# A change to a kernel

A Trainium2 kernel in raw Bass for eight cores. Each change is traced through the code before it is run; then its result is given, and at the end why.

## The inputs

From the reference program:

~~~python
D_MODEL = 1024
BATCH = 1
SEQ = 512
DEPTH = 2
GRID_W = 64
CTX_LEN = 256
N_MIXERS = 4
MIX_CONV = 0
MIX_POOL = 1
MIX_MLA = 2
MIX_CHUNK = 3
BRANCH = D_MODEL
EPS = 1e-6
CONV_WIDTH = 31
POOL_WINDOWS = (2, 4, 8, 16)
POOL_GROUP = BRANCH // len(POOL_WINDOWS)
MLA_HEADS = D_MODEL // 128
MLA_NOPE = 128
MLA_ROPE = 64
MLA_V = 128
MLA_Q_RANK = 3 * D_MODEL // 8
MLA_KV_RANK = D_MODEL // 4
MLA_KVC = MLA_KV_RANK + MLA_ROPE
MLA_SCALE = (MLA_NOPE + MLA_ROPE) ** -0.5
ROPE_THETA = 10000.0
Q_BLOCK = 128
CHUNK = 128
CHUNK_GROUPS = 8
CHUNK_GC = BRANCH // CHUNK_GROUPS
DEPTH_2 = 1
SB_HEADS = 16
SB_HEAD_DIM = 64
SB_WIDTH = SB_HEADS * SB_HEAD_DIM
RET_HEADS = 4
RET_QK_DIM = 256
RET_V_DIM = 2 * RET_QK_DIM
RET_QK_WIDTH = RET_HEADS * RET_QK_DIM
RET_V_WIDTH = RET_HEADS * RET_V_DIM
N_BRANCH = 2
BLOCK = 128
D_FF = -(-8 * D_MODEL // (3 * 256)) * 256
ROPE_BASE = 10000.0
N_MOD = 6
IN_WIDTH = 3 * SB_WIDTH + 2 * RET_QK_WIDTH + 2 * RET_V_WIDTH + N_BRANCH * D_MODEL
def setup_inputs(seed=0):
    out = dict(first_inputs(seed))
    for name, value in second_inputs(seed + 1).items():
        if name != "x":
            out[name + "_2"] = value
    return out
def setup_inputs(seed=0):
    import zlib
    import numpy as np
    out = dict(_drawn_inputs(seed))
    spreads = {}
    factors = {'norm_g': 3.2,
     'b_mod': 5.792,
     'cv_db': 8.0,
     'cv_ln_g': 7.122,
     'cv_ln_b': 8.0,
     'pl_scale': 5.311,
     'g_norm1_2': 13.561,
     'b_branch_2': 62.926,
     'g_norm2_2': 13.07,
     'g_final_2': 8.145}
    for name, (base, spread) in spreads.items():
        noise = np.random.default_rng([zlib.crc32(name.encode()), seed]).standard_normal(out[name].shape)
        drawn = base * np.exp(spread * noise) if base else spread * noise
        out[name] = jnp.asarray(drawn.astype(out[name].dtype))
    for name, factor in factors.items():
        out[name] = (out[name] * factor).astype(out[name].dtype)
    return out
~~~

## The kernel

This version passes the check below. Parts that the changes do not touch are left out, as marked.

~~~python
from contextlib import ExitStack
import numpy as np
import concourse.bass as bass
from concourse import mybir
P = 128
N_CORES = 8
D = 1024
T = 512
OWN = T // N_CORES
KB = D // P
TB = T // P
TILE_W = 256
CONV_W = 31
PAD = CONV_W // 2
PE_TAPS = (6, 6, 6, 6)
# ... lines 16 to 20 left out
FFB = D_FF // P
# ... lines 22 to 31 left out
N_CONV = 0
N_CONV_OUT = N_CONV + 12
N_POOL = N_CONV_OUT + 4
N_GRP = N_POOL + 8
# ... lines 36 to 45 stand in the diff
                  ("split", 2 * g + 4), ("sv", g + 1), fill[2 * g + 1], ("scores", g + 1)]
    items += [("rope",), ("split", 9), ("rk", 0), ("after", 3), ("rq", 0), ("attend", 3), ("gates", "br")]
    items += [("split", 10), ("rk", 1), ("rq", 1), ("ret_scores", 0), ("split", 11), ("rk", 2), ("rg", 2), ("ret_scores", 1)]
    items += [("rk", 3), ("rg", 3), ("ret_scores", 2), ("turn_h", 0), ("ret_scores", 3), ("turn_h", 1), ("mix_h", 0), ("turn_h", 2),
              ("mix_h", 1), ("turn_h", 3), ("mix_h", 2), ("mix_h", 3)]
    items += [("rv", 0), ("gates", "rg"), ("rv", 1), ("head_squares", 0), ("rv", 2), ("head_squares", 1), ("head_norm", 0),
              ("rv", 3), ("head_squares", 2), ("head_norm", 1), ("psb", 0), ("head_squares", 3), ("head_norm", 2),
              ("psb", 1), ("head_norm", 3)]
    items += [("pret", u, i) for i in range(2) for u in range(2)] + [("drain",)]
    items += [("out", 0), ("out", 1), ("drain",), ("norm2",)]
    items += [("ff", j) for j in range(FFB // 2)]
    items += [("ffo", u, i) for i in range(3) for u in range(2)] + [("drain",), ("final",)]
# ... lines 58 to 63 left out
WIDE_TILE = [TILE_NO[item] for item in WIDE_NO]
# ... lines 65 to 68 left out
    return item[0] not in PARTS or item[2] == 0
def is_last(item):
    return item[0] not in PARTS or item[2] == PARTS[item[0]] - 1
# ... lines 72 to 84 left out
def own_blocks(item, part):
    kb = FFB - 2 * KB if item[0] == "ffo" and is_last(item) else KB
# ... lines 87 to 112 left out
MOD_G = 512
N_MOD_GROUPS = 12 * D // MOD_G
MOD_CHUNKS = 4
N_CHUNKS = MOD_CHUNKS * N_MOD_GROUPS
FIRST_GROUPS = 4
# ... lines 118 to 126 stand in the diff
PAD_W = 2 * PAD_C + 1
COLS = {}
_at = 0
for _name, _n in (("norm_g", 16), ("b_mod", 48), ("b_ada", 48), ("cv_db", 8), ("cv_ln_g", 8),
                  ("cv_ln_b", 8), ("pl_scale", 8), ("g_norm1", 8), ("g_norm2", 8), ("g_final", 8),
                  ("b_branch", 16), ("c", 8), ("c_2", 8), ("dw", 8 * CONV_W)):
    COLS[_name] = _at
    _at += _n
N_COLS = _at
# ... lines 136 to 142 left out
def build_program(nc, w_stream, mod_stream, x_in, cols_in, const_in, rope_in, own_in, decay_in, out):
    with ExitStack() as ctx:
        base = 16512
        def place(name, at, n, dt):
            assert at + 4 * n <= 229344 - base, (name, at + 4 * n)
            return nc.alloc_sbuf_tensor_at(name, [P, n], dt, offset=base + at)
        def blocks(t, w):
            return t[:, :].rearrange("p (b w) -> p b w", w=w)
        def sem(name):
            return ctx.enter_context(nc.semaphore(name))
        K = 1024
# ... lines 154 to 157 left out
        h_hi = blocks(place("h_hi", 48 * K, 4096, F32R), T)
        h_lo = blocks(place("h_lo", 64 * K, 4096, F32R), T)
        x_sb = blocks(place("x_sb", 80 * K, 4096, F32), T)
        rs = place("rs", 96 * K, 512, F32)
        cols = place("cols", 98 * K, N_COLS, F32)
        at = (98 * K + 4 * N_COLS + 31) // 32 * 32
        mods = place("mods", at, 96, F32)
        gp = place("gp", at + 4 * 96, 8, F32)
        at = at + 4 * 120
        mean_m = place("mean_m", at, P, F32)
        pool_edge = place("pool_edge", at + 512, 64, F32)
        eye_r = place("eye_r", at + 768, P, F32R)
        ntri_r = place("ntri_r", at + 1280, P, F32R)
        none_r = place("none_r", at + 1792, P, F32R)
        eps_c = place("eps_c", at + 2336, 1, F32)
        var = at + 2368
        g_hi = blocks(place("g_hi", var, 4096, F32R), T)
# ... lines 175 to 183 stand in the diff
        gs_flat = place("gs_sb", v1 + 16 * K, 4096, F32)
        gs_sb = blocks(gs_flat, T)
        first_chunk = [t[:, :].rearrange("p (s k c) -> p s k c", s=4, k=2) for t in (y_flat, gs_flat)]
        sa = blocks(place("sa", v1 + 32 * K, 2048, F32), T)
        sq = blocks(place("sq", v1 + 40 * K, 2048, F32), T)
# ... lines 189 to 210 left out
        gates = blocks(place("gates", var + 16 * K, 2 * KB * OWN, F32), OWN)
# ... lines 212 to 226 left out
        rope = blocks(place("rope", v, 1024, F32), T)
# ... lines 228 to 244 left out
        at_ps = ctx.enter_context(nc.psum_tensor("at_ps", [P, 4, T], F32))
# ... lines 246 to 251 left out
        o_ps = at_ps[:, 2, 0:TILE_W].rearrange("p (m c) -> p m c", m=2)
        hk_banks = [[ps[:, 0, r, :] for r in range(2)], [at_ps[:, r, :] for r in range(2)]]
        cols_in_s, x_in_s, const_in_s, own_in_s = sem("cols_loaded"), sem("x_loaded"), sem("consts_loaded"), sem("own_consts_loaded")
        w_landed = [sem(f"w_landed_{i}") for i in range(RAW_SLOTS)]
        first_in = [sem(f"first_chunk_loaded_{i}") for i in range(FIRST_RING)]
        chunk_in = [sem(f"mod_chunk_loaded_{i}") for i in range(CHUNK_RING)]
# ... lines 258 to 264 stand in the diff
        x_updated = sem("x_updated")
        sq_ready, sq_used, sq_added, root_ready, rs_ready = sem("sq_ready"), sem("sq_used"), sem("sq_added"), sem("root_ready"), sem("rs_ready")
        t_ready, h_hi_ready, h_lo_ready = sem("t_ready"), sem("h_hi_ready"), sem("h_lo_ready")
# ... lines 268 to 277 left out
        y_copied, y_turned, y_taken = sem("y_copied"), sem("y_turned"), sem("y_taken")
# ... lines 279 to 338 left out
        def _(sp):
            sp.dma_start(cols[:, :], cols_in).then_inc(cols_in_s, 16)
            sp.dma_start(x_sb, x_in).then_inc(x_in_s, 16)
            sp.dma_start(c_stage[:, :], const_in).then_inc(const_in_s, 16)
            for c in range(N_FIRST):
# ... lines 344 to 346 left out
                if c >= FIRST_RING:
                    sp.wait_ge(mod_read, c - FIRST_RING + 1)
                sp.dma_start(first_slot(c), mod_stream[c // MOD_CHUNKS, c % MOD_CHUNKS]).then_inc(first_in[c % FIRST_RING], 16)
            sp.dma_start(own_const[:, :], own_in).then_inc(own_in_s, 16)
            for n in range(2, N_TILES):
                slot, floats = raw_slot(n), tile_floats(n)
                if RAW_BEFORE[n] is not None:
                    raw_free(sp, RAW_BEFORE[n])
                else:
                    sp.wait_ge(*slot_opens[slot])
# ... lines 357 to 371 stand in the diff
                nc.tensor.matmul(out_ap, a_hi, b_hi, start=start, stop=False, skip_group_check=True)
                nc.tensor.matmul(out_ap, a_hi, b_lo, start=False, stop=False, skip_group_check=True)
                last = nc.tensor.matmul(out_ap, a_lo, b_hi, start=False, stop=stop, skip_group_check=True)
                if inc is not None:
                    last.then_inc(inc, 1)
# ... lines 377 to 379 left out
            def tile(n, slot, src_hi, src_lo, before_block=None, ks=range(KB), first=True, last=True, finish=True,
                     quarter=None, half_done=None):
                split_ready(n)
                if before_block is None:
                    steps = [(m, k) for m in range(2) for k in ks]
                else:
                    steps = [(m, k) for k in ks for m in range(2)]
                for i, (m, k) in enumerate(steps):
                    if before_block is not None and m == 0:
                        before_block(k)
                    if quarter is not None and i and i % 4 == 0:
                        quarter()
                    c = slice(P * m, P * m + P)
                    inc = (tile_done if m else half_done) if finish and k == ks[-1] else None
                    three(ps[:, slot, m, :], w_hi[:, slot, k, c], w_lo[:, slot, k, c], src_hi[:, k, :], src_lo[:, k, :],
                          first and k == ks[0], last and k == ks[-1], inc)
                if quarter is not None:
                    quarter(True)
            def h_block(fill):
                return lambda k: pe.wait_ge(h_lo_ready, 8 * fill + k + 1)
            def last_stats(u):
# ... lines 401 to 403 left out
                for k in (6, 7):
                    pe.wait_ge(sq_ready, 8 * u + k + 1)
                    nc.tensor.matmul(at_ps[:, 0, :], mean_m[:, :], sq[:, k % SQ_RING, :], start=False,
                                     stop=(k == 7), skip_group_check=True).then_inc(sq_used, 1)
            def norm_stat(u, k):
# ... lines 409 to 411 left out
                nc.tensor.matmul(at_ps[:, STAT_BANK[u], :], mean_m[:, :], sq[:, k % SQ_RING, :], start=(k == 0),
                                 stop=(k == KB - 1), skip_group_check=True).then_inc(sq_used, 1)
            def mod_step(c):
                g, q = c // MOD_CHUNKS, c % MOD_CHUNKS
                i = set_of(g)
                first, n = MOD_SETS[i]
                if c < N_FIRST:
                    chunk = first_slot(c)
                    pe.wait_ge(first_in[c % FIRST_RING], 16 * (c // FIRST_RING) + 16)
                else:
                    slot, use = (c - N_FIRST) % CHUNK_RING, (c - N_FIRST) // CHUNK_RING
                    chunk = mod_chunk[:, slot]
                    pe.wait_ge(chunk_in[slot], 16 * use + 16)
                begin, end = g == first and q == 0, g == first + n - 1 and q == MOD_CHUNKS - 1
                if begin:
                    pe.wait_ge(mods_ready, i)
                at = PAD_C - (g - first)
# ... lines 429 to 437 stand in the diff
                pe.wait_ge(mod_copied, i + 1)
                nc.tensor.matmul(set_ps(n), eye_r[:, :].bitcast(F32), set_cols(cols[:, COLS["b_mod"]:COLS["b_mod"] + 96], first, n),
                                 start=True, stop=False, skip_group_check=True)
                for s in range(2):
# ... lines 442 to 451 stand in the diff
                    mod_turn(i)
                    mod_at[1] = i + 1
                    return
                mod_step(c)
                mod_at[0] = c + 1
                if last and (c + 1) % MOD_CHUNKS:
                    mod_step(c + 1)
# ... lines 459 to 465 stand in the diff
            for k in range(KB):
                norm_stat(0, k)
            def first_mods(q):
                for c in range(MOD_CHUNKS * q, MOD_CHUNKS * q + MOD_CHUNKS):
                    mod_step(c)
                mod_turn(q)
            def first_tile(n, q):
                tile(N_CONV + n, n, h_hi, h_lo, h_block(0), ks=range(2 * q, 2 * q + 2), first=(q == 0), last=(q == 3), finish=(q == 3))
            pe.wait_ge(csil_done, 2)
# ... lines 475 to 480 left out
            def conv_taps(j):
# ... lines 482 to 485 left out
                for m in range(2):
                    for i in range(PE_TAPS[j]):
                        t = CONV_W - PE_TAPS[j] + i
                        last = nc.tensor.matmul(at_ps[:, 1 + m, :], diag[:, diag_at[j % 2] + PE_TAPS[j] * m + i, :],
                                                ypad[:, m, t:t + T], start=(i == 0), stop=(i == PE_TAPS[j] - 1),
                                                skip_group_check=True)
                    last.then_inc(pe_taps_done, 1)
            def conv_sums(ks):
                for k in ks:
                    pe.wait_ge(conv_step, CONV_BEFORE[k // 2 + 1] - 1 + k % 2)
                    nc.tensor.matmul(at_ps[:, 0, :], mean_m[:, :], y_sb[:, k, :], start=(k == 0), stop=(k == KB - 1),
                                     skip_group_check=True).then_inc(conv_summed, 1)
# ... lines 498 to 508 left out
            def square_quarter(last=False):
                mod_quarter(last)
                if squared[0] < KB:
                    for k in range(squared[0], squared[0] + SQ_RING):
                        norm_stat(1, k)
                    squared[0] += SQ_RING
            tile(N_CONV + 11, 1, h_hi, h_lo, quarter=square_quarter)
# ... lines 516 to 530 stand in the diff
                        c = slice(P * m, P * m + P)
                        three(out_ap, w_hi[:, 0, 2 * g + k, c], w_lo[:, 0, 2 * g + k, c], g_hi[:, 2 * g + k, :],
                              g_lo[:, 2 * g + k, :], k == 0, k == 1,
                              (tile_done if g == 3 and m == 1 else grp_done) if k == 1 else None)
# ... lines 535 to 542 stand in the diff
                last.then_inc(y_turned, 1)
            def own_item(item, src, src0, ready):
                bank, before = UNIT_BANK[unit_of(item)], UNIT_BEFORE[unit_of(item)]
                if is_first(item) and before is not None:
                    pe.wait_ge(y_copied, before + 1)
                for part in range(2):
# ... lines 549 to 551 left out
                    for kk in range(blocks_here):
                        k = OWN_KB * part + kk
                        if ready is not None:
                            came, count, step = ready
                            if k % step == 0:
                                pe.wait_ge(came, count + (src0 + k) // step + 1)
                        first = is_first(item) and k == 0
                        final = is_last(item) and part == 1 and kk == blocks_here - 1
                        for ab in range(2):
                            r = slice(OWN * ab, OWN * ab + OWN)
                            last = nc.tensor.matmul(own_ps[bank][r, :], src[:, src0 + k, :],
                                                    raw_own[raw_slot(n)][:, kk, TILE_W * ab:TILE_W * ab + TILE_W],
                                                    start=first, stop=final, skip_group_check=True)
                    last.then_inc(tile_done, 1)
# ... lines 566 to 596 left out
            def pick_h():
                pe.wait_ge(pick_ready, N_CORES)
                for i, part in enumerate((h_hi, h_lo)):
                    for c in range(N_CORES):
                        last = nc.tensor.matmul(at_ps[:, 0, :].rearrange("p (k t) -> p k t", t=OWN), pick[:, c, :],
                                                part[:, :, OWN * c:OWN * c + OWN], start=i == 0 and c == 0,
                                                stop=i == 1 and c == N_CORES - 1, skip_group_check=True)
                last.then_inc(h_picked, 1)
            def scores(g):
# ... lines 606 to 608 left out
                pe.wait_ge(y_taken, UNIT_NO[("sq", g // 2)] + 1)
                pe.wait_ge(*((a_exp, g) if g else (h_own_ready, 1)))
                for j in range(TB):
# ... lines 612 to 615 left out
                    last = nc.tensor.matmul(z_ps[:, j, :].rearrange("p (h t) -> p h t", t=OWN), eye_r[:, :],
                                            over(mask_r[:, j, :], 4), start=False, stop=False, skip_group_check=True)
                last.then_inc(z_done, 1)
            def subtract_after(g):
                pe.wait_ge(sp_split, g + 1)
                for part in (sp_hi, sp_lo):
                    for j in range(TB):
                        for j2 in range(j, TB):
                            last = nc.tensor.matmul(z_ps[:, j, :], (ntri_r if j2 == j else none_r)[:, :], part[:, j2, :],
                                                    start=False, stop=False, skip_group_check=True)
                last.then_inc(after_done, 1)
            def attend(g):
# ... lines 628 to 632 left out
                for p in range(2):
                    c = slice(P * p, P * p + P)
                    for j in range(TB):
                        last = nc.tensor.matmul(o_ps[:, p, :], sbv[:, j, c], att[:, j, c], start=p == 0 and j == 0,
                                                stop=p == 1 and j == TB - 1, skip_group_check=True)
                last.then_inc(o_done, 1)
            def ret_scores(h):
# ... lines 640 to 645 left out
                for j in range(TB):
                    for c in range(2):
                        k = slice(P * j, P * j + P)
                        last = nc.tensor.matmul(at_ps[:, h % 2, OWN * j:OWN * j + OWN], rk[h % 2][:, c, k], rq[:, h, c, :],
                                                start=j == 0 and c == 0, stop=j == TB - 1 and c == 1, skip_group_check=True)
                last.then_inc(s_done, 1)
            def turn_h(q):
# ... lines 653 to 659 left out
                for r in range(2):
                    bank = hk_banks[q % 2][r]
                    for i in range(4):
                        tb, c = 2 * r + i // 2, i % 2
                        for part in (h_hi, h_lo):
                            last = nc.tensor.matmul(bank[:, P * i:P * i + P], part[:, 2 * q + c, P * tb:P * tb + P], eye_r[:, :],
                                                    start=i == 0 and part is h_hi, stop=i == 3 and part is h_lo, skip_group_check=True)
                    last.then_inc(hk_turned, 1)
            def mix_h(q):
# ... lines 669 to 675 left out
                for i in range(2):
                    c = slice(P * i, P * i + P)
                    for j in range(TB):
                        last = nc.tensor.matmul(at_ps[:, 2, TILE_W * i:TILE_W * i + TILE_W], hk[q % 2][:, j, c],
                                                s_own[:, j, :, :].rearrange("p h t -> p (h t)"), start=i == 0 and j == 0,
                                                stop=i == 1 and j == TB - 1, skip_group_check=True)
                last.then_inc(mix_done, 1)
            def head_norm(h):
# ... lines 684 to 686 left out
                for k in range(4):
                    last = nc.tensor.matmul(at_ps[:, h % 2, 0:OWN], mean_m[:, :], head_sq[:, k, :], start=k == 0, stop=k == 3,
                                            skip_group_check=True)
                last.then_inc(head_stat, 1)
            def own_norm(i):
                if i:
                    pe.wait_ge(xo_root, i)
                for k in range(KB):
                    if k % 4 == 0:
                        pe.wait_ge(xo_sq, 2 * i + k // 4 + 1)
                    last = nc.tensor.matmul(at_ps[:, 2, 0:OWN], mean_m[:, :], t_own[:, k, :], start=k == 0, stop=k == KB - 1,
                                            skip_group_check=True)
                last.then_inc(xo_stat, 1)
# ... lines 700 to 718 left out
            for item in PLAN:
# ... lines 720 to 723 left out
                elif kind not in STEPS:
                    src, src0, ready = own_source(kind, item)
                    if ready is not None:
                        pe.wait_ge(*ready)
                    own_item(item, src, src0, ARRIVAL.get(kind) if item[1] == 0 else None)
                    flush()
                    pending = UNIT_NO[unit_of(item)] if is_last(item) else None
# ... lines 731 to 736 stand in the diff
                        subtract_after(item[1])
                    elif kind == "attend":
                        attend(item[1])
                    elif kind == "ret_scores":
                        ret_scores(item[1])
                    elif kind == "turn_h":
# ... lines 743 to 749 left out
                    elif kind == "drain":
# ... lines 751 to 753 left out
        def _(act):
            def split(n, slot):
                act.wait_ge(w_landed[slot], (n - slot) * 8 + 16)
                nc.scalar.activation(w_hi[:, slot], w_raw[:, slot], ACT.Copy).then_inc(w_hi_done, 1)
            def done(n):
                act.wait_ge(tile_done, n + 1)
            def squares(u, k, src):
# ... lines 761 to 766 left out
                nc.scalar.activation(sq[:, k % SQ_RING, :], src, ACT.Square).then_inc(sq_ready, 1)
            def log_table():
                nc.scalar.preload_act_table_set("natural_log_exp_and_others")
            def inverse_root(u):
                log_table()
                act.wait_ge(sq_used, 8 * u + 8 if u < 2 else 16 + 2 * (u - 1))
                nc.scalar.activation(rs[:, :], at_ps[:, STAT_BANK[u], :], ACT.Ln, bias=eps_c[:, 0:1]).then_inc(root_ready, 1)
                act.wait_ge(root_ready, u + 1)
                nc.scalar.activation(rs[:, :], rs[:, :], ACT.Exp, scale=-0.5).then_inc(rs_ready, 1)
            def norm_hi(u, n_free, ks=range(KB)):
# ... lines 777 to 780 left out
                for k in ks:
                    act.wait_ge(t_ready, 8 * idx + k + 1)
                    c = mod_col(r, part, k)
                    nc.scalar.activation(h_hi[:, k, :], sa[:, k % 4, :], ACT.Identity,
                                         bias=mods[:, c:c + 1]).then_inc(h_hi_ready, 1)
            def update_steps(n0, u):
# ... lines 787 to 804 stand in the diff
                first, n = MOD_SETS[i]
                act.wait_ge(mod_summed, i + 1)
# ... lines 807 to 814 stand in the diff
                squares(0, k, x_sb[:, k, :])
            inverse_root(0)
            split(0, 0)
            norm_hi(0, 0, range(2))
            split(1, 1)
            norm_hi(0, 0, range(2, KB))
            for j in range(4):
# ... lines 822 to 836 left out
                for m in range(2):
                    for i in range(PE_TAPS[j]):
                        c = COLS["dw"] + CONV_W * (2 * j + m) + CONV_W - PE_TAPS[j] + i
                        last = nc.scalar.activation(diag[:, diag_at[j % 2] + PE_TAPS[j] * m + i, :],
                                                    eye_r[:, :].bitcast(F32), ACT.Copy, scale=cols[:, c:c + 1])
                    last.then_inc(diag_ready, 1)
                if j in (1, 3):
                    take_set(4 + j // 2)
            act.wait_ge(mod_read, N_FIRST)
            def gate(j):
                n = N_CONV + 8 + j
                done(n)
                nc.scalar.activation(gs_sb[:, 2 * j:2 * j + 2, :], ps[:, n % 2], ACT.Silu).then_inc(gs_ready, 1)
# ... lines 850 to 860 left out
            def ln_activate(k):
                act.wait_ge(ln_t, k + 1)
                c = COLS["cv_ln_b"] + k
                nc.scalar.activation(sa[:, k % 4, :], sa[:, k % 4, :], ACT.Silu, bias=cols[:, c:c + 1]).then_inc(ln_silu, 1)
# ... lines 865 to 873 left out
            norm_hi(2, N_POOL)
            act.wait_ge(pads_done, 2)
            for j in range(4):
                n = N_POOL + j
                done(n)
# ... lines 879 to 901 stand in the diff
            done(N_GRP)
            split(N_GRP + 2, N_GRP % 2)
            act.wait_ge(own_in_s, 16)
# ... lines 905 to 914 left out
            def wide_first(item):
# ... lines 916 to 919 left out
                if i:
                    act.wait_ge(z_done if kind == "sk" else o_done, i)
# ... lines 922 to 930 left out
            def own_rest(item):
                kind, i, u = item[0], item[1], UNIT_NO[unit_of(item)]
                if kind == "ff":
                    act.wait_ge(y_turned, u + 1)
                    if i:
                        act.wait_ge(y_taken, u)
                    nc.scalar.activation(f_silu[:, :, :], turn_ps.rearrange("p (c s) t -> p c s t", s=2)[:, :, 0, :],
                                         ACT.Silu).then_inc(f_silu_done, 1)
# ... lines 939 to 957 left out
            def inverse_own(src, dst, scale, stat, count, root, rs_sem):
                act.wait_ge(stat, count)
                nc.scalar.activation(dst, src, ACT.Ln, scale=scale, bias=eps_c[:, 0:1]).then_inc(root, 1)
                act.wait_ge(root, count)
                nc.scalar.activation(dst, dst, ACT.Exp, scale=-0.5).then_inc(rs_sem, 1)
            pending = later = None
            for item in PLAN:
# ... lines 965 to 983 left out
                else:
                    if kind == "pick_h":
                        act.wait_ge(h_picked, 1)
# ... lines 987 to 992 stand in the diff
                        act.wait_ge(after_done, item[1] + 1)
                        nc.scalar.activation(z_tmp[:, :], z_flat, ACT.Exp).then_inc(a_exp, 1)
                    elif kind == "attend":
                        later = item[1]
                    elif kind == "rope":
                        act.wait_ge(mods_ready, len(MOD_SETS))
                        act.dma_start(rope, rope_in).then_inc(rope_in_s, 16)
# ... lines 1000 to 1012 left out
                    elif kind == "gates" and item[1] == "br":
                        act.wait_ge(y_taken, UNIT_NO[("br", 3)] + 1)
                        nc.scalar.activation(gates[:, :, :], gates[:, :, :], ACT.Sigmoid).then_inc(gates_done, 1)
                    elif kind == "gates":
                        act.wait_ge(y_taken, UNIT_NO[("rg", 3)] + 1)
                        nc.scalar.activation(rg[:, :, :], rg[:, :, :], ACT.Silu).then_inc(gates_done, 1)
                        log_table()
                    elif kind == "head_squares":
                        h = item[1]
                        act.wait_ge(y_taken, UNIT_NO[("rv", h)] + 1)
# ... lines 1023 to 1039 left out
                    elif kind == "drain" and pending is not None:
# ... lines 1041 to 1043 left out
        def _(dve):
            def split(n, slot):
                dve.wait_ge(w_hi_done, n + 1)
                nc.vector.tensor_tensor(w_lo[:, slot], w_raw[:, slot], w_hi[:, slot].bitcast(F32), ALU.subtract).then_inc(w_lo_done, 1)
            def done(n):
                dve.wait_ge(tile_done, n + 1)
            def low(dst, src, hi, inc, scale=None):
                if scale is None:
                    nc.vector.tensor_tensor(dst, src, hi.bitcast(F32), ALU.subtract).then_inc(inc, 1)
                else:
                    nc.vector.scalar_tensor_tensor(dst, src, scale, hi.bitcast(F32), ALU.mult, ALU.subtract).then_inc(inc, 1)
            def gain(u):
# ... lines 1056 to 1058 left out
                dve.wait_ge(mods_ready, {2: M_POOL_NORM, 3: M_MIX_NORM}[u])
                nc.vector.scalar_tensor_tensor(gp[:, :], mods[:, c:c + 8], 1.0, cols[:, g:g + 8], ALU.add,
                                               ALU.mult).then_inc(gp_ready, 1)
# ... lines 1062 to 1064 left out
            def norm(u, ks=range(KB)):
                idx = NORM_NO[u]
                r, part = SHIFT[u]
                def lows(k):
                    dve.wait_ge(h_hi_ready, 8 * FILL[u] + k + 1)
                    c = mod_col(r, part, k)
                    nc.vector.scalar_tensor_tensor(h_lo[:, k, :], sa[:, k % 4, :], mods[:, c:c + 1],
                                                   h_hi[:, k, :].bitcast(F32), ALU.add, ALU.subtract).then_inc(h_lo_ready, 1)
                for k in ks:
                    if k >= 4:
                        dve.wait_ge(h_lo_ready, 8 * FILL[u] + k - 3)
                    nc.vector.scalar_tensor_tensor(sa[:, k % 4, :], x_sb[:, k, :], gp[:, k:k + 1], rs[:, :], ALU.mult,
                                                   ALU.mult).then_inc(t_ready, 1)
# ... lines 1078 to 1091 left out
            def update_steps(n0, u, gate, x0):
                r, part = GATE[gate]
                dve.wait_ge(mods_ready, {"conv": M_CONV_GATE, "pool": M_POOL_GATE}[gate])
                for j in range(4):
# ... lines 1096 to 1098 left out
                    for m in range(2):
# ... lines 1100 to 1105 left out
                        nc.vector.scalar_tensor_tensor(x_sb[:, k, :], ps[:, n % 2, m, :], mods[:, c:c + 1], x_sb[:, k, :],
                                                       ALU.mult, ALU.add).then_inc(x_updated, 1)
# ... lines 1108 to 1214 left out
            for j in range(4):
# ... lines 1216 to 1220 left out
                for lvl in range(j + 1):
                    d = 1 << lvl
                    dst = pool_a if (j - lvl) % 2 == 0 else pool_b
# ... lines 1224 to 1277 left out
            step = [0]
# ... lines 1279 to 1303 left out
            def wide_split(w):
                slot = raw_slot(WIDE_TILE[w])
# ... lines 1306 to 1404 left out
            for item in PLAN:
# ... lines 1406 to 1415 left out
                else:
# ... lines 1417 to 1430 left out
                    elif kind == "gain2":
                        dve.wait_ge(mods_ready, len(MOD_SETS))
# ... lines 1433 to 1440 left out
                    elif kind in ("norm2", "final"):
# ... lines 1442 to 1447 left out
                        else:
                            nc.vector.tensor_tensor(t_own[:, :, :], x_gain[:, :, :], over(rs_own[:, :], KB), ALU.mult).then_inc(out_ready, 1)
                    elif kind == "drain" and pending is not None:
# ... lines 1451 to 1459 left out
def _shape_constants():
# ... lines 1461 to 1473 left out
        for half in range(2):
# ... lines 1475 to 1478 left out
    rope = np.stack([np.cos(ang), np.sin(ang)], axis=1).astype(f)
# ... lines 1480 to 1491 left out
def kernel(**inputs):
# ... lines 1493 to 1510 left out
    for item, part in TILES:
        kind, j = item[:2]
        if kind in WIDE:
# ... lines 1514 to 1523 left out
        tile = np.zeros((P, OWN_KB, 2 * TILE_W), np.float32)
        tile[:, :own_blocks(item, part)] = both.reshape(-1, P, 2 * TILE_W).transpose(1, 0, 2)
        tiles.append(tile.reshape(P, -1))
    assert len(tiles) == N_TILES
    w_stream = np.stack(tiles)
# ... lines 1529 to 1534 stand in the diff
        "g_final": a["g_final_2"], "b_branch": a["b_branch_2"], "c": a["c"], "c_2": a["c_2"],
        "dw": a["cv_dw"][0].reshape(CONV_W, KB, P).transpose(1, 0, 2),
    }
    cols = np.ascontiguousarray(np.concatenate([_columns(vectors[n]) for n in COLS], axis=1))
    assert cols.shape == (P, N_COLS)
    x_t = np.ascontiguousarray(a["x"][0].T.reshape(KB, P, T).transpose(1, 0, 2))
    const, rope, own, decay = _shape_constants()
# ... lines 1542 to 1550 left out
~~~

## The check

Each version is built for the chip and then run in the instruction-level simulator with its race detector on. The run must end, and the outputs must be finite and agree with the reference within bounds. A version can fail by a data race, a semaphore race, a deadlock, NaN or inf, wrong values, a read of memory that it has not written, or a refusal by the build. The simulator fills memory that was never written with NaN and refuses most reads of bytes that still belong to an earlier tile. The race detector takes semaphore waits and drains, with what follows from them, as order. Queue order serves between TensorE's matmuls and transposes, except in the row-tile case below; on another engine it does not order a compute instruction's write after an earlier compute instruction's read, whatever the distance. It also counts as data races, when nothing orders them, two engines on one PSUM bank and 32-partition quadrant, reads included; two matmuls from different row tiles of one tiling mode into one bank and quadrant; and two Pool instructions in which different Q7 cores both read or both write the same 16 partitions, the cores being counted from each operand's start partition. A wait on an engine's compute instruction covers its earlier compute instructions. Most reads of SBUF or PSUM bytes last written under another tensor's name are refused, padding included.

## Change 1, to the kernel above

~~~diff
--- before.py
+++ after.py
@@ -36,10 +36,11 @@
 N_POOL_OUT = N_GRP + 1
 N_SB = N_POOL_OUT + 4
 WIDE = ("sk", "sv", "rk")
-STEPS = ("pick_h", "split", "scores", "after", "attend", "gain2", "rope", "gates", "ret_scores", "turn_h", "mix_h", "drain", "head_squares",
+STEPS = ("late", "late_sum", "late_turn", "pick_h", "split", "scores", "after", "attend", "gain2", "rope", "gates", "ret_scores", "turn_h", "mix_h", "drain", "head_squares",
          "head_norm", "norm2", "final")
 def plan():
-    items = [("sk", 0), ("pick_h",), ("split", 2), ("sv", 0), ("sq", 0), ("sq", 1), ("gain2",), ("scores", 0)]
+    items = [("sk", 0), ("pick_h",), ("split", 2), ("late", 6), ("sv", 0), ("late_sum", 5), ("sq", 0), ("late_turn", 9), ("sq", 1), ("gain2",),
+             ("scores", 0)]
     fill = [("br", 0), ("br", 1), ("br", 2), ("br", 3), ("rg", 0), ("rg", 1)]
     for g in range(GROUPS - 1):
         items += [("split", 2 * g + 3), ("sk", g + 1), ("after", g), fill[2 * g], ("attend", g),
@@ -118,9 +119,14 @@
 N_FIRST = MOD_CHUNKS * FIRST_GROUPS
 FIRST_RING = 8
 CHUNK_RING = 3
-MOD_SETS = ((0, 1), (1, 1), (2, 1), (3, 1), (4, 2), (6, 4), (10, 2), (12, 4), (16, 6), (22, 2))
-MAX_SET = 6
-M_CONV_GATE, M_POOL_NORM, M_POOL_GATE, M_MIX_NORM, M_FFN_NORM, M_FFN_GATE = (i + 1 for i in range(4, 10))
+MOD_SETS = ((0, 1), (1, 1), (2, 1), (3, 1), (4, 2), (6, 4), (10, 2), (12, 4), (16, 4), (20, 4))
+MAX_SET = 4
+M_CONV_GATE, M_POOL_NORM, M_POOL_GATE, M_MIX_NORM = (i + 1 for i in range(4, 8))
+LATE_GROUP = N_MOD_GROUPS // 2
+N_EARLY = MOD_CHUNKS * LATE_GROUP
+N_LATE = N_CHUNKS - N_EARLY
+def reads_of(g):
+    return MOD_CHUNKS * g if g <= LATE_GROUP else N_EARLY + (g - LATE_GROUP) // 2
 def set_of(g):
     return max(i for i, (first, _) in enumerate(MOD_SETS) if first <= g)
 PAD_C = 31
@@ -175,9 +181,12 @@
         g_lo = blocks(place("g_lo", var + 16 * K, 4096, F32R), T)
         v = var + 32 * K
         mod_chunk = place("mod_chunk", v, CHUNK_RING * 2 * MOD_G, F32)[:, :].rearrange("p (s k c) -> p s k c", s=CHUNK_RING, k=2)
-        csil = place("csil", v + 12 * K, 2 * KB * PAD_W, F32)[:, :].rearrange("p (i k c) -> p i k c", i=2, k=KB)
-        mod_copy = place("mod_copy", v + 16 * K, TILE_W, F32)
-        mod_sel = place("mod_sel", v + 17 * K, 2 * MAX_SET, F32)[:, :].rearrange("p (h i) -> p h i", h=2)
+        csil = blocks(place("csil", v + 12 * K, KB * PAD_W, F32), PAD_W)
+        one_col = place("one_col", v + 14 * K, PAD_W, F32)
+        c2_silu = place("c2_silu", v + 14 * K + 256, KB, F32)
+        mod_sel = place("mod_sel", v + 14 * K + 512, 2 * MAX_SET, F32)[:, :].rearrange("p (h i) -> p h i", h=2)
+        mod_copy = place("mod_copy", v + 15 * K, TILE_W, F32)
+        mod_acc = place("mod_acc", v + 16 * K, 2 * MOD_G, F32)
         v1 = v + 20 * K
         y_flat = place("y_sb", v1, 4096, F32)
         y_sb = blocks(y_flat, T)
@@ -258,7 +267,8 @@
         w_hi_done, w_lo_done = sem("w_hi_done"), sem("w_lo_done")
         tile_done = sem("tile_done")
         half_ready = sem("half_ready")
-        csil_zeroed = sem("csil_zeroed")
+        csil_zeroed, one_col_done = sem("csil_zeroed"), sem("one_col_done")
+        late_step = sem("late_mod_step")
         csil_done, consts_done, pads_done = sem("csil_done"), sem("consts_done"), sem("pads_done")
         mod_read, mod_copied = sem("mod_chunks_read"), sem("mod_copied")
         mod_summed, mods_ready, gp_ready = sem("mod_summed"), sem("mods_ready"), sem("gp_ready")
@@ -357,15 +367,39 @@
                 sp.dma_start(raw_at[slot][:, 0:floats], w_stream[n, :, 0:floats]).then_inc(w_landed[slot], 16)
         @block.gpsimd
         def _(pool):
-            nc.gpsimd.memset(csil[:, :, :, :], 0.0).then_inc(csil_zeroed, 1)
+            nc.gpsimd.memset(csil[:, :, :], 0.0).then_inc(csil_zeroed, 1)
+            nc.gpsimd.memset(one_col[:, :], 0.0).then_inc(one_col_done, 1)
+            pool.wait_ge(one_col_done, 1)
+            nc.gpsimd.memset(one_col[:, PAD_C:PAD_C + 1], 1.0).then_inc(one_col_done, 1)
             pool.wait_ge(mods_ready, FIRST_GROUPS)
             def load(c):
                 slot = (c - N_FIRST) % CHUNK_RING
-                if c >= N_FIRST + CHUNK_RING:
+                if c >= N_EARLY + CHUNK_RING:
+                    pool.wait_ge(late_step, 2 * (c - CHUNK_RING - N_EARLY + 1))
+                elif c >= N_FIRST + CHUNK_RING:
                     pool.wait_ge(mod_read, c - CHUNK_RING + 1)
                 pool.dma_start(mod_chunk[:, slot], mod_stream[c // MOD_CHUNKS, c % MOD_CHUNKS]).then_inc(chunk_in[slot], 16)
+            def late(l):
+                (p, kb), c = divmod(l, KB), N_EARLY + l
+                slot, use = (c - N_FIRST) % CHUNK_RING, (c - N_FIRST) // CHUNK_RING
+                chunk = mod_chunk[:, slot].rearrange("p k c -> p (k c)")
+                pool.wait_ge(chunk_in[slot], 16 * use + 16)
+                if l == 0:
+                    pool.wait_ge(csil_done, 2)
+                if kb == 0:
+                    if p:
+                        pool.wait_ge(mod_read, N_EARLY + p)
+                    nc.gpsimd.tensor_scalar(mod_acc[:, :], chunk, c2_silu[:, 0:1], 1.0, ALU.mult, ALU.mult).then_inc(late_step, 2)
+                else:
+                    nc.gpsimd.tensor_scalar(chunk, chunk, c2_silu[:, kb:kb + 1], 1.0, ALU.mult, ALU.mult).then_inc(late_step, 1)
+                    pool.wait_ge(late_step, 2 * l + 1)
+                    nc.gpsimd.tensor_tensor(mod_acc[:, :], mod_acc[:, :], chunk, ALU.add).then_inc(late_step, 1)
             for c in range(N_FIRST, N_CHUNKS):
                 load(c)
+                if c >= N_EARLY + CHUNK_RING - 1:
+                    late(c - N_EARLY - CHUNK_RING + 1)
+            for l in range(N_LATE - CHUNK_RING + 1, N_LATE):
+                late(l)
         @block.tensor
         def _(pe):
             def three(out_ap, a_hi, a_lo, b_hi, b_lo, start, stop, inc=None):
@@ -429,9 +463,23 @@
                 for b in range(2):
                     for half in range(2):
                         t = 32 * (2 * b + half)
-                        last = nc.tensor.matmul(at_ps[t:t + 32, 3, 0:TILE_W], csil[:, g // (N_MOD_GROUPS // 2), 2 * q + b, at:at + 32],
+                        last = nc.tensor.matmul(at_ps[t:t + 32, 3, 0:TILE_W], csil[:, 2 * q + b, at:at + 32],
                                                 chunk[:, b, TILE_W * half:TILE_W * half + TILE_W], start=begin, stop=end,
                                                 skip_group_check=True)
+                last.then_inc(mod_read, 1)
+            def late_sum(p):
+                g = LATE_GROUP + 2 * p
+                i = set_of(g)
+                first, n = MOD_SETS[i]
+                pe.wait_ge(late_step, 2 * KB * (p + 1))
+                if g == first:
+                    pe.wait_ge(mods_ready, i)
+                for b in range(2):
+                    at = PAD_C - (g + b - first)
+                    for half in range(2):
+                        t, c = 32 * (2 * b + half), MOD_G * b + TILE_W * half
+                        last = nc.tensor.matmul(at_ps[t:t + 32, 3, 0:TILE_W], one_col[:, at:at + 32], mod_acc[:, c:c + TILE_W],
+                                                start=g == first, stop=g + 2 == first + n, skip_group_check=True)
                 last.then_inc(mod_read, 1)
             def mod_turn(i):
                 first, n = MOD_SETS[i]
@@ -442,10 +490,24 @@
                     last = nc.tensor.matmul(set_ps(n)[:, s], mod_copy[:, P * s:P * s + P], mod_sel[:, :, 0:n], start=False, stop=s == 1,
                                             skip_group_check=True)
                 last.then_inc(mod_summed, 1)
+            LATE_AT = {(N_CONV_OUT + 3, 0): (late_sum, 0), (N_POOL + 4, 1): (late_sum, 1), (N_POOL + 5, 1): (mod_turn, 7),
+                       (N_POOL + 6, 0): (late_sum, 2), (N_POOL + 7, 3): (late_sum, 3), (N_POOL_OUT + 3, 0): (late_sum, 4)}
+            def late_quarters(n, quarter=None):
+                count = [0]
+                def step(last=False):
+                    if quarter is not None:
+                        quarter(last)
+                    if (n, count[0]) in LATE_AT:
+                        do, i = LATE_AT[n, count[0]]
+                        if do is late_sum and i == 0:
+                            pe.wait_ge(one_col_done, 2)
+                        do(i)
+                    count[0] += 1
+                return step
             mod_at = [N_FIRST, FIRST_GROUPS]
             def mod_quarter(last=False):
                 c, i = mod_at
-                if i == len(MOD_SETS):
+                if i == set_of(LATE_GROUP):
                     return
                 end = MOD_CHUNKS * sum(MOD_SETS[i])
                 if c == end:
@@ -459,7 +521,7 @@
                     mod_at[0] = c + 2
             def update_tiles(n0, fill, u, src_hi=h_hi, src_lo=h_lo, ready=None):
                 for j in range(4):
-                    tile(n0 + j, (n0 + j) % 2, src_hi, src_lo, ready if j == 0 else None, quarter=mod_quarter,
+                    tile(n0 + j, (n0 + j) % 2, src_hi, src_lo, ready if j == 0 else None, quarter=late_quarters(n0 + j, mod_quarter),
                          half_done=half_ready if j == 3 else None)
                 last_stats(u)
             pe.wait_ge(consts_done, 1)
@@ -516,15 +578,17 @@
             update_tiles(N_CONV_OUT, 1, 2, src_hi=g_hi, src_lo=g_lo, ready=h_block(1))
             tile(N_POOL, 0, h_hi, h_lo, h_block(2), quarter=mod_quarter)
             for i in range(1, 8):
-                tile(N_POOL + i, i % 2, h_hi, h_lo, quarter=mod_quarter)
-            assert mod_at == [N_CHUNKS, len(MOD_SETS)]
+                tile(N_POOL + i, i % 2, h_hi, h_lo, quarter=late_quarters(N_POOL + i))
+            assert mod_at == [N_EARLY, set_of(LATE_GROUP)]
             split_ready(N_GRP)
             for g in range(4):
                 pe.wait_ge(g_lo_ready, 2 * g + 2)
                 if g == 0:
                     pe.wait_ge(w_hi_done, N_GRP + 2)
+                elif g == 1:
+                    mod_turn(8)
                 elif g == 2:
-                    pe.wait_ge(mods_ready, len(MOD_SETS))
+                    pe.wait_ge(mods_ready, 9)
                 for m in range(2):
                     out_ap = (ps[:, 1, m, :], at_ps[:, m, :], at_ps[:, 2 + m, :], ps[:, 0, m, :])[g]
                     for k in range(2):
@@ -535,8 +599,7 @@
             update_tiles(N_POOL_OUT, 3, 3, ready=h_block(3))
             def turn(u):
                 pe.wait_ge(y_copied, u + 1)
-                if u:
-                    pe.wait_ge(y_taken, u)
+                pe.wait_ge(*((y_taken, u) if u else (mods_ready, len(MOD_SETS))))
                 for c in range(2):
                     last = nc.tensor.transpose(turn_flat[:, P * c:P * c + P], y_copy[:, u % 2, P * c:P * c + P],
                                                eye_r[:, :].bitcast(F32))
@@ -731,6 +794,10 @@
                 else:
                     if kind == "pick_h":
                         pick_h()
+                    elif kind == "late_sum":
+                        late_sum(item[1])
+                    elif kind == "late_turn":
+                        mod_turn(item[1])
                     elif kind == "scores":
                         scores(item[1])
                     elif kind == "after":
@@ -787,18 +854,14 @@
                 for j in range(4):
                     if j < 3:
                         done(n0 + j)
-                        if u == 2 and j == 1:
-                            copy_set(7)
                         split(n0 + j + 2, (n0 + j) % 2)
-                        if u == 2 and j == 1:
-                            take_set(7)
                     for m in range(2):
                         act.wait_ge(x_updated, x_count(u, 2 * j + m))
                         squares(u, 2 * j + m, x_sb[:, 2 * j + m, :])
                 inverse_root(u)
             def copy_set(i):
                 first, n = MOD_SETS[i]
-                act.wait_ge(mod_read, MOD_CHUNKS * (first + n))
+                act.wait_ge(mod_read, reads_of(first + n))
                 act.wait_ge(mod_summed, i)
                 nc.scalar.activation(mod_copy[:, :], at_ps[:, 3, 0:TILE_W], ACT.Copy).then_inc(mod_copied, 1)
             def take_set(i):
@@ -807,8 +870,8 @@
                 nc.scalar.activation(set_cols(mods, first, n), set_ps(n), ACT.Copy).then_inc(mods_ready, 1)
             act.wait_ge(cols_in_s, 16)
             act.wait_ge(csil_zeroed, 1)
-            for i, name in enumerate(("c", "c_2")):
-                nc.scalar.activation(csil[:, i, :, PAD_C], cols[:, COLS[name]:COLS[name] + 8], ACT.Silu).then_inc(csil_done, 1)
+            for name, dst in (("c", csil[:, :, PAD_C]), ("c_2", c2_silu[:, :])):
+                nc.scalar.activation(dst, cols[:, COLS[name]:COLS[name] + 8], ACT.Silu).then_inc(csil_done, 1)
             act.wait_ge(x_in_s, 16)
             act.wait_ge(pads_done, 1)
             for k in range(KB):
@@ -879,23 +942,21 @@
                 if j:
                     act.wait_ge(g_lo_ready, 2 * j)
                 nc.scalar.activation(vpad[:, :, POOL_PAD:POOL_PAD + T], ps[:, n % 2], ACT.Copy).then_inc(v_copied, 1)
-                if j == 3:
-                    copy_set(8)
                 split(n + 2, n % 2)
-                if j == 3:
-                    take_set(8)
                 for m in range(2):
                     act.wait_ge(pooled, 2 * j + m + 1)
                     nc.scalar.activation(g_hi[:, 2 * j + m, :], pool_b[:, m, 0:T], ACT.Copy).then_inc(g_hi_ready, 1)
             for j in range(4):
                 n = N_POOL + 4 + j
                 done(n)
+                if j == 3:
+                    copy_set(8)
                 nc.scalar.activation(gs_sb[:, 2 * j:2 * j + 2, :], ps[:, n % 2], ACT.Silu).then_inc(gs_ready, 1)
-                if j == 1:
-                    copy_set(9)
+                if j == 0:
+                    copy_set(7)
                 split(n + 2, n % 2)
-                if j == 1:
-                    take_set(9)
+                if j in (0, 3):
+                    take_set(7 if j == 0 else 8)
             for k in range(KB):
                 act.wait_ge(grp_y, k + 1)
                 nc.scalar.activation(h_hi[:, k, :], sa[:, k % 4, :], ACT.Copy).then_inc(h_hi_ready, 1)
@@ -987,6 +1048,10 @@
                         nc.scalar.activation(h_own[:, :, :], at_ps[:, 0, :].rearrange("p (k t) -> p k t", t=OWN), ACT.Copy).then_inc(h_own_ready, 1)
                     elif kind == "split":
                         wide_split(item[1])
+                    elif kind == "late_sum":
+                        copy_set(9)
+                    elif kind == "late_turn":
+                        take_set(item[1])
                     elif kind == "scores":
                         softplus_log(item[1])
                     elif kind == "after":
@@ -1529,6 +1594,8 @@
     mod = np.concatenate([a["w_mod"][0], a["w_mod"][1], a["w_ada_2"][0]], axis=1)
     mod[:, :2 * D] = mod[:, :2 * D].reshape(D, 2, FIRST_GROUPS, TILE_W).transpose(0, 2, 1, 3).reshape(D, 2 * D)
     mod_stream = np.ascontiguousarray(mod.reshape(4, 2, P, N_MOD_GROUPS, MOD_G).transpose(3, 0, 2, 1, 4))
+    late = mod[:, MOD_G * LATE_GROUP:].reshape(KB, P, LATE_GROUP // 2, 2, MOD_G).transpose(2, 0, 1, 3, 4)
+    mod_stream[LATE_GROUP:] = late.reshape(LATE_GROUP, MOD_CHUNKS, P, 2, MOD_G)
     vectors = {
         "norm_g": a["norm_g"], "b_mod": a["b_mod"], "b_ada": a["b_ada_2"], "cv_db": a["cv_db"], "cv_ln_g": a["cv_ln_g"],
         "cv_ln_b": a["cv_ln_b"], "pl_scale": a["pl_scale"], "g_norm1": a["g_norm1_2"], "g_norm2": a["g_norm2_2"],
~~~

### Trace

1. The hunks in order.
   - The plan gains `late`, `late_sum` 5 and `late_turn` 9.
   - `MOD_SETS` is regrouped with `MAX_SET` 4, and `reads_of` is added.
   - SBUF: `csil` shrinks. `one_col`, `c2_silu` and `mod_acc` are new, and `mod_sel` and `mod_copy` move.
   - Semaphores `one_col_done` and `late_step` are new.
   - Pool now multiplies and adds the late chunks.
   - PE gains `late_sum` into at_ps bank 3, `LATE_AT` and `late_quarters`. Its waits at group g==2 and in `turn(0)` change.
   - ACT moves the copy and take of sets 7, 8 and 9. The host repacks `mod_stream[12:]`.

2. Counts. `N_MOD_GROUPS` = 12·1024/512 = 24, `LATE_GROUP` = 12, `N_EARLY` = 48, `N_LATE` = 48, so p runs 0..5. Sets 7, 8 and 9 start at 12, 16 and 20, four groups each. `reads_of` gives 48 at 12, 50 at 16, 52 at 20 and 54 at 24. PE gives 48 increments from `mod_step` and six from `late_sum`, 54 in all. These agree.

3. Host layout. `late` is (6, 8, 128, 2, 512), indexed p, kb, partition, group in pair, column. Reshaped to (12, 4, ...), chunk l = 8p+kb lies at row 12 + l//4, position l%4. `load(48+l)` reads exactly that. The multiplier is `c2_silu[:, kb]`, matching rows 128·kb onward. Values are consistent.

4. Space inside the area at v. `mod_chunk` is 3·1024·4 = 12288 B, ending at 12K. `csil` is 8·63·4 = 2016 B under 2K. `one_col` is 252 B under 256. `c2_silu` is 32 B, and `mod_sel` is 32 B at 14K+512. `mod_copy` is 1 KiB at 15K, and `mod_acc` is 4096 B from 16K to 20K, exactly where `v1` starts. There is no overlap among these. Do left-out buffers overlay v while the late work lives? `rope`'s DMA waits `mods_ready` at 10, which follows the last chunk read. The other placements are left out.

5. First writes. ACT writes `csil` after `csil_zeroed` 1 and writes `c2_silu` whole. Pool waits `csil_done` 2 before l=0. `one_col` is zeroed, waited on, then given its 1.0. PE waits `one_col_done` 2 before its first use. No byte is read before it is written.

6. Pool order. The skill's GPSIMD page says consecutive Pool instructions are no barrier between cores; here each conflicting pair is given a wait.
   - l=0 writes `mod_acc` and brings `late_step` to 2.
   - l=1 scales the chunk in place (3), waits for 3, then adds (4). Reaching 3 needs both earlier increments, so the read of `mod_acc` is covered.
   - Middle, l=11: it waits for 23, which needs all earlier adds (22) and its own scale.
   - l=8 overwrites `mod_acc` after `mod_read` ≥ 49, that is after `late_sum(0)`, which itself waited for 16.
   - Last, l=47: it waits for 95 and ends at 96, the value `late_sum(5)` needs.
   
   All increments are Pool's. Operands start at partition 0, so the cores line up.

7. Ring reuse. `load(51)` waits for `late_step` 2, chunk 48 done. `load(50)` waits for `mod_read` 48, chunk 47 read. `load(95)` waits for 2·(95−3−48+1) = 90, and l=44 has brought it to 90. The last `late` calls are 45, 46 and 47. `chunk_in[slot]` is never advanced before its reader has passed. This closes.

8. Is an increment of 2 on a compute instruction legal? The skill's key constraints say compute semaphores go by 1. No printed line shows the builder enforcing that. A small doubt remains.

9. The `late_sum` arithmetic. The 1.0 sits at column 31; slice start 31−(g+b−first) puts it in row g+b−first. Each b writes two quadrants, 32(2b+half). The other rows get zeros. `mod_turn` then sums through `mod_sel`, as it does for the early sets, whose two b's hold partial sums. Start is on g==first, once per quadrant, and the second pair adds. Values hold.

10. Does `late_sum(0)` deadlock at `(N_CONV_OUT+3, 0)`? It needs `mods_ready` 7 and `late_step` 16. The old code had `copy_set(7)`, needing 64 reads, after tile `N_CONV_OUT+1`. With four chunks a tile, set 6 was therefore turned several tiles sooner. The early quarters are unchanged, so 48 reads and turn 6 precede. ACT's take of set 6 is in left-out lines, before the moved set 7. Pool needs only `mod_read` 48 to reach 16. No cycle is seen.

11. Set 7. `late_sum(1)` is in tile `N_POOL+4`. ACT copies after `done(N_POOL+4)`, splits `N_POOL+6`, then waits for `mod_summed` 8. PE turns in tile `N_POOL+5`, whose weights ACT split earlier. `late_sum(2)` in `N_POOL+6` waits for `mods_ready` 8. The split precedes the take, so this closes.

12. Set 8. `late_sum(3)` closes tile `N_POOL+7`. ACT copies, runs Silu, splits `N_GRP+1` and takes. PE's g==0 needs `w_hi_done` `N_GRP+2`, given before the take. At g==1 `mod_turn(8)` feeds the take. At g==2, PE waits for 9 before writing bank 3. This closes.

13. Set 9. `late_sum(4)` in tile `N_POOL_OUT+3` clears bank 3, where group 2 put its output. Tile `N_POOL_OUT` waited `h_lo_ready` up to 32, which follows every `grp_y`, hence DVE's bank reads. Between p=4 and p=5 come `sk` 0, `pick_h` (bank 0) and `sv` 0; the wide tiles' banks are left out.

14. Plan order. PE: `late_sum(5)`, `sq` 0, `mod_turn(9)`, `sq` 1, then the flush with `turn(0)`, which waits for `mods_ready` 10. ACT: `copy_set(9)` waits for `mod_read` 54 and `mod_summed` 9, then `sq` 0, then `take_set(9)`. PE turns before `sq` 1, so ACT's take is fed and `turn(0)` is freed. `("late", 6)` has no printed handler and is in STEPS, so it acts as nothing. `gain2` on DVE waits for 10 after this point. No cycle is seen.

15. Left out and untouched: `slot_opens`, and any use of the removed `M_FFN_NORM` and `M_FFN_GATE`. Apart from `rope`'s, a DMA opening on the last `mods_ready` could stall, but no printed line shows one.

16. Weighing. Pool's sums, the ring, the bank 3 handovers and the three set sequences all close. The riskiest new accesses are those of the last set: `late_sum(4)` in tile `N_POOL_OUT+3`, `late_sum(5)` inside the plan and ACT's `take_set(9)`, all in bank 3; `turn(0)`'s wait for `mods_ready` 10 closes the take's read against the transposes. The remaining risk is a left-out overlay, or a load waiting on the now later final set. The forecast is a pass.

Verdict before the run: it passes the check (chance of passing: 73 in 100).

### Result

The version passed the check. It also gave the right result on a Trainium2 chip.

## Why change 1 passed

A near version failed with a data race:

~~~text
PsumBankConflict: PSUM bank conflict (core 0): PE WRITE(at_ps) and the earlier Activation READ(at_ps) both use PSUM bank 7, partitions 0-31, and nothing orders them: the earlier instruction is Activation instruction #220 and engine PE is only synchronized with Activation instructions through #219.
Prior Instruction I-5326 : ACT Activation wait:S[mod_summed]>=10 out=[dt.float32@mods_57_set+80:[[96, 128], [1, 2], [2, 2], [4, 4]]] in=[dt.float32@at_ps_set+1792:[[2048, 128], [1, 16]], 0, 1, 0] func=ActivationFunctionType.Copy  update:S[mods_ready]++1
[cut]
~~~

From that version to this one:

~~~diff
--- before.py
+++ after.py
@@ -600,6 +600,5 @@
             def turn(u):
                 pe.wait_ge(y_copied, u + 1)
-                if u:
-                    pe.wait_ge(y_taken, u)
+                pe.wait_ge(*((y_taken, u) if u else (mods_ready, len(MOD_SETS))))
                 for c in range(2):
                     last = nc.tensor.transpose(turn_flat[:, P * c:P * c + P], y_copy[:, u % 2, P * c:P * c + P],
~~~

The easiest place to break is PSUM bank 7. The late final set is now finished inside the plan, next to the transposes of `turn(0)`.

The earlier kernel ordered this with `pe.wait_ge(mods_ready, len(MOD_SETS))` at `g == 2`. The change lowers that to `pe.wait_ge(mods_ready, 9)`, because set 9, begun by `late_sum(4)` in tile `N_POOL_OUT+3`, is only completed by `("late_sum", 5)` and turned by `("late_turn", 9)`. ACT's `take_set(9)` then reads bank 7 after `mod_summed` reaches 10.

In the near version `turn(0)` waited only for `y_copied` 1. Its message names Activation #220, waiting for `mod_summed` >= 10, reading `at_ps_set+1792` and incrementing `mods_ready`. PE was synchronized only through #219. The PE write is not named by id. The only line that differs stands in front of the transposes of `turn(0)`, and with it the race is gone, so the write is issued there or later; the first transpose into `turn_flat` fits, though its placement is left out.

The line `pe.wait_ge(*((y_taken, u) if u else (mods_ready, len(MOD_SETS))))` adds a wait for 10, which covers #220. It cannot starve, since PE issues `mod_turn(9)` before `sq` 1 and `turn(0)` follows that.

The deciding rule, stated by the message and by the Trainium skill's PSUM page, is that two engines on one bank and quadrant need an order, whatever the columns. On a chip this version gave the right result; no chip run of the near version is shown.

The trace in hindsight. The forecast was right. Step 14 decided it: it placed `mod_turn(9)` before `sq` 1 and let `turn(0)` wait for `mods_ready` 10. Step 16 named that wait as the guard against the transposes, which is what the near version's message shows.

Steps 4, 10, 13 and 15 rested on left-out lines: overlays at `v`, the take of set 6, the wide tiles' banks, and `slot_opens`. Step 14 assumed that no flush comes before `mod_turn(9)` and that `("late", 6)` does nothing.

The pass settles that no deadlock follows from the later last `mods_ready`. Step 8's doubt is also settled: `then_inc(late_step, 2)` on a Pool instruction was accepted by the build and gave the right result on the chip.

To carry over. When a change moves the last read of a shared PSUM bank later and weakens an early wait that covered all such reads, find the next access to that bank by another engine, reads included, and check that a wait now covers the moved read, and that its producer is issued before the wait.
